# A change to a kernel

A Trainium2 kernel in raw Bass. Each change is traced through the code before it is run; then its result is given, and at the end why.

## The inputs

From the reference program:

~~~python
D_MODEL = 1024
BATCH = 1
SEQ = 512
DEPTH = 1
DEC_BATCH = 8
DEC_SEQ = 1
PAST_LEN = 2048
PAGE_SIZE = 128
HEAD_DIM = 64
HEADS_A = 8
DILATED_CONFIGS = ((128, 1), (512, 4), (2048, 16))
WINDOW_A = 2048
HEADS_B = 8
KV_HEADS_B = 2
GROUP_B = HEADS_B // KV_HEADS_B
WINDOW_B = 128
BLOCK = 128
ROPE_THETA = 10000.0
NORM_EPS = 1e-6
NEG_INF = -1e30
SCALE = HEAD_DIM ** -0.5
WIDTH_A = HEADS_A * HEAD_DIM
WIDTH_B = HEADS_B * HEAD_DIM
KV_WIDTH_B = KV_HEADS_B * HEAD_DIM
IN_WIDTHS = (WIDTH_A, WIDTH_A, WIDTH_A, WIDTH_B, KV_WIDTH_B, KV_WIDTH_B, D_MODEL, D_MODEL)
D_IN = sum(IN_WIDTHS)
SPLIT_POINTS = tuple(int(v) for v in np.cumsum(IN_WIDTHS)[:-1])
N_KEYS = 128
N_EXPERTS = N_KEYS * N_KEYS
PEER_HEADS = 8
PEER_TOPK = 16
PEER_HALF = 128
PEER_QUERY_DIM = 2 * PEER_HALF
PEER_CHUNK = 128
kernel_name = 'hybrid_dilated_swa_peer_step'
_drawn_inputs = setup_inputs
def setup_inputs(seed: int = 0) -> dict:
    key = jax.random.key(seed)
    ks = jax.random.split(key, 20)
    def nrm(k, shape, scale):
        return jax.random.normal(k, shape, jnp.float32) * scale
    win_a = min(WINDOW_A, PAST_LEN)
    win_b = min(WINDOW_B, PAST_LEN)
    return {
        'x_prompt': nrm(ks[0], (BATCH, SEQ, D_MODEL), 1.0),
        'x_sample': nrm(ks[1], (DEC_BATCH, DEC_SEQ, D_MODEL), 1.0),
        'cache_a_k': nrm(ks[2], (DEPTH, DEC_BATCH, win_a, HEADS_A, HEAD_DIM), 1.0),
        'cache_a_v': nrm(ks[3], (DEPTH, DEC_BATCH, win_a, HEADS_A, HEAD_DIM), 1.0),
        'cache_b_k': nrm(ks[4], (DEPTH, DEC_BATCH, win_b, KV_HEADS_B, HEAD_DIM), 1.0),
        'cache_b_v': nrm(ks[5], (DEPTH, DEC_BATCH, win_b, KV_HEADS_B, HEAD_DIM), 1.0),
        'norm_mix': 1.0 + nrm(ks[6], (DEPTH, D_MODEL), 0.1),
        'w_in': nrm(ks[7], (DEPTH, D_MODEL, D_IN), D_MODEL ** -0.5),
        'w_branch_a': nrm(ks[8], (DEPTH, WIDTH_A, D_MODEL), WIDTH_A ** -0.5),
        'w_branch_b': nrm(ks[9], (DEPTH, WIDTH_B, D_MODEL), WIDTH_B ** -0.5),
        'w_out': nrm(ks[10], (DEPTH, D_MODEL, D_MODEL), D_MODEL ** -0.5),
        'sink_b': nrm(ks[11], (DEPTH, HEADS_B), 0.5),
        'norm_ffn': 1.0 + nrm(ks[12], (DEPTH, D_MODEL), 0.1),
        'w_peer_q': nrm(ks[13], (DEPTH, D_MODEL, PEER_HEADS * PEER_QUERY_DIM), D_MODEL ** -0.5),
        'peer_sub_keys': nrm(ks[14], (DEPTH, 2, N_KEYS, PEER_HALF), PEER_HALF ** -0.5),
        'peer_u': nrm(ks[15], (DEPTH, N_EXPERTS, D_MODEL), D_MODEL ** -0.5),
        'peer_v': nrm(ks[16], (DEPTH, N_EXPERTS, D_MODEL), 0.5),
        'norm_final': 1.0 + nrm(ks[17], (D_MODEL,), 0.1),
    }
def setup_inputs(seed=0):
    import zlib
    import numpy as np
    out = dict(_drawn_inputs(seed))
    spreads = {}
    factors = {'sink_b': 7.301}
    for name, (base, spread) in spreads.items():
        noise = np.random.default_rng([zlib.crc32(name.encode()), seed]).standard_normal(out[name].shape)
        drawn = base * np.exp(spread * noise) if base else spread * noise
        out[name] = __import__('jax').numpy.asarray(drawn.astype(out[name].dtype))
    for name, factor in factors.items():
        out[name] = (out[name] * factor).astype(out[name].dtype)
    return out
~~~

## The kernel

This version passes the check below. Parts that the changes do not touch are left out, as marked.

~~~python
import numpy as np
import concourse.bass as bass
from concourse import mybir
from contextlib import ExitStack
P = 128
D = 1024
KO = D // P
SEQ, DEC, PAST = 512, 8, 2048
TILES = SEQ // P
SAMPLE = TILES
ALL = TILES + 1
HD, HA, HB, KVB = 64, 8, 8, 2
NH = HA + HB
WA, WB, WK = HA * HD, HB * HD, KVB * HD
QA, KA, VA, QB, KB, VB = 0, WA, 2 * WA, 3 * WA, 3 * WA + WB, 3 * WA + WB + WK
ZW = 3 * WA + WB + 2 * WK
# ... lines 17 to 20 left out
CHUNK = 512
NK, PH, TOPK = 128, 8, 16
SLOTS = PH * TOPK
# ... lines 24 to 26 left out
RECTS_AT = [(a, na, nb, sum(m * n for _, m, n in RECTS[:i])) for i, (a, na, nb) in enumerate(RECTS)]
CAND = sum(m * n for _, m, n in RECTS)
LOW = -3e38
FAR = 96
QUAD = 4
GATES = 4 * ALL
SLOT0, LAG = 31, 11
G = 2
R = P // G
NHEADS = TILES * PH
ROUNDS = (TILES * SLOTS + DEC) // G
UQ = (TILES * SLOTS + DEC) // QUAD
PROMPT_Q = TILES * SLOTS // QUAD
TILE_Q = SLOTS // QUAD
LAGS_FIRST = {"query": 0, "query_out": 0, "score": 1, "score_out": 1, "lists": 2, "sums": 3, "pick": 4, "spread": 5, "weigh": 5,
              "index": 6}
LAGS = {"query": 0, "query_out": 0, "score": 1, "score_out": 1, "lists": 3, "sums": 4, "pick": 5, "spread": 6, "weigh": 7, "index": 8}
# ... lines 44 to 53 stand in the diff
        t, hd = divmod(i, NH)
        if hd == 0 and t == 0:
            put(x, "gate", 0)
            put(x, "gate", 1)
            put(x, "turned", 0)
            put(x, "gate", 2)
            put(x, "first", 0)
            put(x, "gate", 3)
        elif hd == 0:
# ... lines 63 to 68 stand in the diff
        if i + 4 < GATES:
            put(x, "gate", i + 4)
        if i < DEC:
            put(x, "sample_qk", i)
        elif i == 8:
            put(x, "sample_soft")
        elif i == 9:
            put(x, "sample_norm")
        elif i == 10:
            put(x, "sample_turn")
        elif 11 <= i < 15:
            put(x, "sample_pv", 2 * (i - 11))
            put(x, "sample_pv", 2 * (i - 11) + 1)
        elif i == 15:
            put(x, "sample_own")
    put(SLOT0 + 34, "post", TILES - 1)
    for t, (a, b, c, d, e) in {0: (19, 20, 21, 21, 22), 1: (33, 34, 35, 35, 36), 2: (66, 67, 68, 73, 74),
                               SAMPLE: (68, 69, 70, 75, 76), 3: (70, 71, 72, 77, 78)}.items():
        put(a, "branches", t, 0)
        put(b, "branches", t, 1)
        put(c, "merged", t)
        put(d, "out", t, 0)
        put(e, "out", t, 1)
    for t in range(ALL):
        x = head_at(t, 0)
        put(x - 4 if t else x - 3, "square", t)
        put(x - 2, "norm", t)
        put(x - 1, "hidden", t)
        for h in range(PH):
            x = head_at(t, h)
            for stage, lag in (LAGS if t else LAGS_FIRST).items():
                if t == SAMPLE and stage in ("spread", "index"):
                    continue
                put(x + lag, stage, t, h)
    put(head_at(SAMPLE, PH - 1) + 8, "sample_turn_lists")
    for n in range(NHEADS):
# ... lines 105 to 123 stand in the diff
            head.append(p)
# ... lines 125 to 143 stand in the diff
    where, filled, before, last = [], [], [], {}
    for s in range(slots):
        b = buffers(s)
        where.append(b)
        before.append(last.get(b))
        filled.append(where.count(b))
        last[b] = s
    return where, filled, before
UR, VR = 4, 8
U_AT, U_FILL, U_OLD = ring(TILES * SLOTS + DEC, lambda s: s % UR)
V_AT, V_FILL, V_OLD = ring(TILES * SLOTS + DEC, lambda s: s % VR)
def hybrid_step_kernel(nc, x_p, x_s, cak, cav, cbk, cbv, g_mix, w_in, w_a, w_b, w_o, sink, g_ffn, w_pq, subk,
# ... lines 156 to 162 left out
    with ExitStack() as ctx:
# ... lines 164 to 167 left out
        GT = sb("GT", [P, ALL, 2 * D])
        WR = sb("WR", [P, 16 * D])
        XS = sb("XS", [P, KO * ALL * P])
# ... lines 171 to 175 left out
        gmix = sb("gmix", [P, KO])
# ... lines 177 to 184 left out
        wS = sb("wS", [P, 2, TOPK])
        idG = sb("idG", [P, R])
        oTs = sb("oTs", [P, KO, DEC])
# ... lines 188 to 199 left out
        Z = arena[:, 0:ALL * ZW].rearrange("p (t n) -> p t n", t=ALL)
        KT = arena[:, ALL * ZW:ALL * ZW + KTW].rearrange("p (c n) -> p c n", c=WA // P)
        KBT = arena[:, ALL * ZW + KTW:ALL * ZW + KTW + KBTW].rearrange("p (g n) -> p g n", g=KVB)
        xT = XS[:, :].rearrange("p (k n) -> p k n", k=KO)
        w_ring = [WR[:, i * KO * CHUNK:(i + 1) * KO * CHUNK].rearrange("p (k n) -> p k n", k=KO) for i in range(2)]
        qT = arena[:, SAMPLE * ZW:SAMPLE * ZW + D].rearrange("p (k n) -> p k n", k=KO)
        O = arena[:, SAMPLE * ZW + D:SAMPLE * ZW + 2 * D]
        KD = arena[:, SAMPLE * ZW + 2 * D:SAMPLE * ZW + 2 * D + 4 * HD]
        oT = [Z[:, t, 0:D].rearrange("p (k n) -> p k n", k=KO) for t in range(TILES)]
# ... lines 209 to 215 left out
        SA = WR[:, 8 * D:16 * D]
# ... lines 217 to 219 left out
        qbc = [SA[:, s0 + 3 * WA + i * D:s0 + 3 * WA + (i + 1) * D] for i in range(2)]
        s1 = s0 + 3 * WA + 2 * D
        sS = SA[:, s1:s1 + 5 * 64].rearrange("p (c n) -> p c n", c=5)
        sP = SA[0:64, s1 + 320:s1 + 320 + 640]
# ... lines 224 to 229 stand in the diff
        hidden, resid = gate_a, gate_b
        w_q0 = GT[:, SAMPLE, :].rearrange("p (k n) -> p k n", k=KO)
        wide = [WR[:, j * 2 * D:(j + 1) * 2 * D] for j in range(4)] + [arena[:, ALL * ZW:ALL * ZW + 2 * D], PP[:, :]]
        w_q = [w_q0] + [a.rearrange("p (k n) -> p k n", k=KO) for a in wide]
        w_q7 = [a.rearrange("p (k n) -> p k n", k=4) for a in (arena[:, ALL * ZW + 2 * D:ALL * ZW + 3 * D],
                                                               arena[:, SAMPLE * ZW:SAMPLE * ZW + D])]
        gfin, gffn = Z[:, 3, D:2 * D], GF[:, D:2 * D]
        hnT = XS[:, 0:D].rearrange("p (k n) -> p k n", k=KO)
        qpT = XS[:, D:D + 512].rearrange("p (b c n) -> p b c n", b=2, c=2)
        Ssc = XS[:, D + 512:2 * D].rearrange("p (b c n) -> p b c n", b=2, c=2)
        eF = GF[:, 768:768 + SLOTS]
        topv = GF[:, 896:960].rearrange("p (b c k) -> p b c k", b=2, c=2)
# ... lines 242 to 248 stand in the diff
        junk, yjunk = O, [Z[:, c, VA:VA + CHUNK] for c in range(2)]
        ss, std, rstd = stats[:, 0:5], stats[:, 5:10], stats[:, 10:15]
        nm, den, rden, es = stats[:, 16:32], stats[:, 32:48], stats[:, 48:64], stats[:, 64:72]
# ... lines 252 to 256 left out
        bank = [ctx.enter_context(nc.psum_tensor(f"bank{i}", [P, CHUNK], f32)) for i in range(8)]
        acc = [bank[6:8], bank[2:4]]
        S = {}
# ... lines 260 to 264 left out
        for n in ("x_in", "const_in", "w_in0", "w_in1", "ab_in0", "ab_in1", "out_in0", "out_in1", "wq0_in", "gffn_in", "gfin_in",
                  "x_zero", "copies", "stat", "std", "rstd", "xs", "rot", "rot_s", "probs", "pv", "onorm", "merged",
                  "dve", "kvzero", "q_out", "kv_in0", "kv_in1", "q_in0", "q_in1", "v_in0", "v_in1", "v_in2",
                  "qk", "sP", "sE", "sW", "sO", "sT", "hn", "hstat", "hstd", "u_used", "v_used", "gelu", "w", "diag",
                  "ystat", "ysum", "ystd", "y_out", "gexp_in", "gexp", "chosen", "listed", "gated", "y_ready", "hn_out",
                  "id_in", "es_in", "es_out", "sg", "swm", "tT", "kd", "eps", "g_out", "ga_in", "gb_in",
                  "eV", "vi", "wS", "copies_b"):
# ... lines 272 to 274 left out
        wq_in = [sem(f"wq_in{h}") for h in range(PH)]
        x_again_in = [sem(f"x_again{t}") for t in range(ALL)]
# ... lines 277 to 282 left out
        w_o_v = w_o.rearrange("(k p) n -> p k n", p=P)
        w_pq_v = w_pq.rearrange("(k p) n -> p k n", p=P)
        CHUNK_AT = [QA, KA, VA, QB] + [ZW + c * CHUNK for c in range(4)]
        XLOADS, CONSTS = 16 * ALL, 16 * 14
        Z_ORDER = (SAMPLE, 0, 1, 2, 3)
        def misc_bank(*item):
            return 4 + MISC[item] % 2
        def filled(eng, *item):
            eng.wait_ge(full[misc_bank(*item)], MISC0 + MISC[item] // 2 + 1)
            return bank[misc_bank(*item)]
# ... lines 293 to 301 left out
        def _(sp):
# ... lines 303 to 305 left out
            sp.dma_start(GT[0:DEC, SAMPLE, 0:D], x_s).then_inc(S["x_in"], 16)
# ... lines 307 to 309 left out
            sp.dma_start(w_ring[0], w_in_v[:, :, 0:CHUNK]).then_inc(S["w_in0"], 16)
# ... lines 311 to 318 left out
            def chunk(c):
                sp.dma_start(w_ring[c % 2], w_in_v[:, :, CHUNK_AT[c]:CHUNK_AT[c] + CHUNK]).then_inc(S[f"w_in{c % 2}"], 16)
            def past(k, landed, ca, cb, b):
                sp.dma_start(k[:, 0:WA], ca[b, PAST - P:PAST, :]).then_inc(landed, 16)
                sp.dma_start(k[0:FAR, WA:2 * WA], ca[b, PAST - CHUNK:PAST - P:4, :]).then_inc(landed, 16)
                sp.dma_start(k[0:FAR, 2 * WA:3 * WA], ca[b, 0:PAST - CHUNK:16, :]).then_inc(landed, 16)
# ... lines 325 to 330 left out
            sp.wait_ge(full[2 + SAMPLE], 1)
# ... lines 332 to 342 left out
            sp.dma_start(q_scratch[:, 0:WA], Z[0:DEC, SAMPLE, QA:QA + WA]).then_inc(S["q_out"], 16)
            sp.dma_start(q_scratch[:, WA:WA + WB], Z[0:DEC, SAMPLE, QB:QB + WB]).then_inc(S["q_out"], 16)
            sp.dma_start(aks[:, PAST - 1, :], Z[0:DEC, SAMPLE, KA:KA + WA]).then_inc(S["q_out"], 16)
            sp.dma_start(avs[:, PAST - 1, :], Z[0:DEC, SAMPLE, VA:VA + WA]).then_inc(S["q_out"], 16)
            sp.dma_start(bks[:, P - 1, :], Z[0:DEC, SAMPLE, KB:KB + WK]).then_inc(S["q_out"], 16)
            sp.dma_start(bvs[:, P - 1, :], Z[0:DEC, SAMPLE, VB:VB + WK]).then_inc(S["q_out"], 16)
# ... lines 349 to 354 left out
            for t in range(TILES):
                sp.wait_ge(S["rot"], t + 1)
                rows = slice(t * P, (t + 1) * P)
                sp.dma_start(akp[rows, :], Z[:, t, KA:KA + WA]).then_inc(stored[t], 16)
                sp.dma_start(avp[rows, :], Z[:, t, VA:VA + WA]).then_inc(stored[t], 16)
                if t == TILES - 1:
                    sp.dma_start(bkp, Z[:, t, KB:KB + WK]).then_inc(stored[t], 16)
                    sp.dma_start(bvp, Z[:, t, VB:VB + WK]).then_inc(stored[t], 16)
            for b in range(2, DEC):
                if b in (3, 7):
                    filled(sp, "gate", 4 if b == 3 else 9, 0)
# ... lines 366 to 371 left out
            for b in range(DEC):
                if b >= 3:
                    sp.wait_ge(S["sO"], b - 2)
# ... lines 375 to 379 left out
            def branch_weights(batch, c):
                if batch == 0:
                    filled(sp, "gate", GATES - 1 - (1 - c) * ALL, 0)
                else:
                    filled(sp, "out", BATCHES[batch - 1][-1], c, 0)
                cols = slice(c * CHUNK, (c + 1) * CHUNK)
# ... lines 386 to 393 stand in the diff
                h = n % PH
                sp.dma_start(w_q0, w_pq_v[:, :, 2 * h * P:(2 * h + 2) * P]).then_inc(S["wq0_in"], 16)
            def x_again(t):
                sp.wait_ge(S["merged"], 2 * MIX_ORDER[t] + 2)
                n = P if t < TILES else DEC
                sp.dma_start(gate_b[t][0:n, :], x_p[t * P:(t + 1) * P, :] if t < TILES else x_s).then_inc(x_again_in[t], 16)
            def kept_weights(h):
# ... lines 401 to 445 stand in the diff
            filled(sp, "out", 3, 1, 0)
            kept_weights(3)
            kept_weights(4)
# ... lines 449 to 454 left out
            sp.dma_start(hn_scratch, hidden[SAMPLE][0:DEC, :]).then_inc(S["hn_out"], 16)
            answer(2)
            sp.wait_ge(S["hn_out"], 16)
            filled(sp, "query", SAMPLE, PH - 1, 0)
# ... lines 459 to 462 left out
            sp.dma_start(y_s, resid[SAMPLE][0:DEC, :]).then_inc(S["y_out"], 16)
# ... lines 464 to 469 left out
        def _(pool):
            nc.gpsimd.memset(GT[:, SAMPLE, 0:D], 0.0).then_inc(S["x_zero"], 1)
# ... lines 472 to 493 left out
            def fetch_u(s):
# ... lines 495 to 498 left out
                if s == 0:
                    filled(pool, "out", 0, 1, 0)
                if U_OLD[s] is not None:
                    pool.wait_ge(S["u_used"], U_OLD[s] + 1)
                pool.nop(nofuse=True)
# ... lines 504 to 510 stand in the diff
                    pool.wait_ge(S["v_used"], V_OLD[s] // G + 1)
                pool.nop(nofuse=True)
                gather(V[V_AT[s]], pv, expert_v(s), v_landed[V_AT[s]])
            for pieces in PLAN:
                for piece in pieces:
                    if piece[0] == "quad":
                        q = piece[1]
# ... lines 518 to 524 stand in the diff
        def _(act):
            act.wait_ge(S["x_in"], XLOADS)
            act.wait_ge(S["eps"], 1)
            for t in range(ALL):
# ... lines 529 to 532 left out
            for m in range(ALL):
                act.wait_ge(full[2 + m], 1)
                nc.scalar.activation(Z[:, m, KB:KB + 2 * WK], bank[2 + m][:, 0:2 * WK], ACT.Copy).then_inc(free[2 + m], 1)
            for c in range(4):
                for m in Z_ORDER:
                    act.wait_ge(full[2 + m], 2 + c)
                    nc.scalar.activation(Z[:, m, CHUNK_AT[c]:CHUNK_AT[c] + CHUNK], bank[2 + m][:, :], ACT.Copy)\
                        .then_inc(free[2 + m], 1)
            def evac(dst, *item, blocks=4, cols=P):
                b = filled(act, *item)
                nc.scalar.activation(dst, b[:, 0:blocks * P].rearrange("p (k n) -> p k n", n=P)[:, :, 0:cols], ACT.Copy)\
                    .then_inc(free[misc_bank(*item)], 1)
            def exp_scores(t, hd):
                n = (t + 1) * P if hd < HA else min(t + 1, 2) * P
# ... lines 547 to 549 left out
            def turn_out(t, hd):
                n = (t + 1) * P if hd < HA else min(t + 1, 2) * P
# ... lines 552 to 561 left out
            def regroup(dst, src, done):
                for j in range(G):
                    for e in range(G):
                        last = nc.scalar.activation(dst[R * e:R * e + R, j:TOPK:G], src[R * j:R * j + R, e:TOPK:G], ACT.Copy)
                last.then_inc(done, 1)
            for pieces in PLAN:
                for stage, *at in pieces:
                    if stage == "quad" and at[0] == UQ:
# ... lines 570 to 573 left out
                    elif stage == "spread":
                        t, h = at
                        n = PH * t + h
                        act.wait_ge(S["chosen"], n + 1)
                        if n >= 2:
                            act.wait_ge(S["vi"], n - 1)
                        regroup(eV[:, n % 2, :], eF[:, h * TOPK:(h + 1) * TOPK], S["eV"])
                    elif stage == "turn_w":
# ... lines 582 to 588 stand in the diff
                        b = filled(act, "gate", at[0], 0)
                        nc.scalar.activation(GT[:, m, c * CHUNK:(c + 1) * CHUNK], b[:, :], ACT.Sigmoid)\
                            .then_inc(free[misc_bank("gate", at[0], 0)], 1)
                    elif stage == "turned":
# ... lines 593 to 599 left out
                    elif stage == "first":
                        exp_scores(at[0], 0)
                        exp_scores(at[0], 1)
                    elif stage == "att":
# ... lines 604 to 607 left out
                    elif stage == "end":
# ... lines 609 to 623 left out
                    elif stage == "sample_turn":
                        b = filled(act, "sample_turn", 0)
                        nc.scalar.activation(sPT, b[:, 0:320].rearrange("p (c n) -> p c n", c=5), ACT.Copy)\
                            .then_inc(free[misc_bank("sample_turn", 0)], 1)
                    elif stage == "merged":
                        n = P if at[0] < TILES else DEC
                        evac(mT[at[0]][:, 0:4, 0:n], "merged", at[0], 0, cols=n)
                        evac(mT[at[0]][:, 4:8, 0:n], "merged", at[0], 1, cols=n)
                    elif stage == "square":
# ... lines 633 to 635 left out
                        if t == 1:
                            filled(act, "query", 0, PH - 1, 0)
# ... lines 638 to 643 left out
                    elif stage == "query_out":
                        t, h = at
                        evac(qpT[:, h % 2, :, :], "query", t, h, 0, blocks=2)
                    elif stage == "score_out":
                        t, h = at
                        n = PH * t + h
# ... lines 650 to 657 left out
                    elif stage == "finish" and at[1] == 0:
                        t = at[0]
                        n, b = (P if t < TILES else DEC), acc[t % 2]
                        act.wait_ge(S["v_used"], SLOTS // G * (t + 1) if t < TILES else ROUNDS)
# ... lines 662 to 670 left out
        def _(pe):
            pe.wait_ge(S["id_in"], 32)
            def transpose_x(m):
                pe.wait_ge(S["xs"], m + 1)
                for half in range(2):
                    if m:
                        pe.wait_ge(free[half], m)
# ... lines 678 to 680 left out
                    last.then_inc(full[half], 1)
            transpose_x(0)
            for m in range(ALL):
# ... lines 684 to 688 left out
                for k in range(KO):
                    last = nc.tensor.matmul(bank[2 + m][:, 0:2 * WK], xT[:, k, m * P:(m + 1) * P], w_ring[1][:, k, 0:2 * WK],
                                            start=(k == 0), stop=(k == KO - 1))
                last.then_inc(full[2 + m], 1)
            for c in range(4):
                pe.wait_ge(S[f"w_in{c % 2}"], 16 * (c // 2 + 1 + c % 2))
                for m in Z_ORDER:
                    pe.wait_ge(free[2 + m], 1 + c)
                    for k in range(KO):
                        last = nc.tensor.matmul(bank[2 + m][:, :], xT[:, k, m * P:(m + 1) * P], w_ring[c % 2][:, k, :],
                                                start=(k == 0), stop=(k == KO - 1))
# ... lines 700 to 709 left out
            def span(t, hd):
                return (0, t + 1) if hd < HA else (max(t - 1, 0), t + 1)
            def score(t, hd):
                lo, hi = span(t, hd)
                h = hd % 8
                r = slice(HD * (h % 2), HD * (h % 2) + HD)
                pe.wait_ge(free[hd % 2], nth(t, hd))
                keys = KT[r, h // 2, lo * P:hi * P] if hd < HA else KBT[r, h // 4, lo * P:hi * P]
# ... lines 718 to 727 left out
            def values(t, hd):
# ... lines 729 to 735 left out
                at = VA + h * HD if hd < HA else VB + (h // 4) * HD
                for k in range(hi - lo):
                    last = nc.tensor.matmul(bank[i][:, h * HD:(h + 1) * HD], PrT[:, hd % 2, k * P:(k + 1) * P],
                                            Z[:, lo + k, at:at + HD], start=(k == 0), stop=(k == hi - lo - 1))
                last.then_inc(S["pv"], 1)
            def sampled(b):
# ... lines 742 to 749 left out
                                         v[:, c * WA + pair * P:c * WA + (pair + 1) * P],
                                         sPT[:, c, b * 8:b * 8 + 8], start=(c == 0), stop=(c == 2))
                for c in range(2):
                    last = nc.tensor.matmul(bank[6][:, 256 + b * 8:256 + b * 8 + 8], v[:, 3 * WA + c * WK:3 * WA + (c + 1) * WK],
# ... lines 754 to 760 stand in the diff
                b, n = acc[t % 2], (P if t < TILES else DEC)
                if v % TILE_Q == 0:
                    if t == 0:
                        pe.wait_ge(free[6], 7)
# ... lines 765 to 772 left out
                    for c in range(2):
                        nc.tensor.matmul(b[c][0:n, :], ident[0:n, 0:n], resid[t][0:n, c * CHUNK:(c + 1) * CHUNK],
                                         start=True, stop=False, skip_group_check=True)
                if t == SAMPLE:
                    pe.wait_ge(S["swm"], 1)
                    for j in range(QUAD):
                        s = QUAD * v + j
                        pe.wait_ge(v_landed[V_AT[s]], 16 * V_FILL[s])
                        for c in range(2):
                            last = nc.tensor.matmul(b[c][0:n, :], WM[:, s - TILES * SLOTS, :], V[V_AT[s]][:, c * CHUNK:(c + 1) * CHUNK],
                                                    start=False, stop=s == TILES * SLOTS + DEC - 1, skip_group_check=True)
# ... lines 784 to 790 stand in the diff
                        pe.wait_ge(v_landed[V_AT[s]], 16 * V_FILL[s])
# ... lines 792 to 798 stand in the diff
            for pieces in PE_PLAN:
                for stage, *at in pieces:
                    if stage == "quad":
                        quad(at[0])
                    elif stage == "gate":
# ... lines 804 to 806 left out
                        for k in range(KO):
                            last = nc.tensor.matmul(b[:, :], xT[:, k, m * P:(m + 1) * P], w_ring[c % 2][:, k, :],
                                                    start=(k == 0), stop=(k == KO - 1))
                        last.then_inc(landed, 1)
                    elif stage == "turned":
# ... lines 812 to 814 left out
                        transposes(Z[:, t, QA:QA + WA], 4, "turned", t, 0)
                        transposes(Z[:, t, KA:KA + WA], 4, "turned", t, 1)
                        transposes(Z[:, t, QB:QB + WB], 4, "turned", t, 2)
                        transposes(KD, 2, "turned", t, 3)
                    elif stage == "first":
# ... lines 820 to 825 left out
                    elif stage == "att":
# ... lines 827 to 832 left out
                    elif stage == "end":
                        values(at[0], NH - 1)
                    elif stage == "post":
                        t = at[0]
                        pe.wait_ge(S["onorm"], 2 * t + 2)
                        transposes(O[:, 0:CHUNK], 4, "post", t, 0)
                        transposes(O[:, CHUNK:D], 4, "post", t, 1)
# ... lines 840 to 859 left out
                    elif stage == "branches":
                        t, c = at
                        n = P if t < TILES else DEC
                        pe.wait_ge(S[f"ab_in{c}"], 32 * (BATCH[t] + 1))
                        if t == SAMPLE:
# ... lines 865 to 869 left out
                        for br in range(2):
                            b, landed = take("branches", t, c, br)
                            for k in range(4):
                                last = nc.tensor.matmul(b[0:n, :], outs[:, 4 * br + k, :], w_mix[c][:, 4 * br + k, :],
                                                        start=(k == 0), stop=(k == 3))
                            last.then_inc(landed, 1)
                    elif stage == "merged":
# ... lines 877 to 879 left out
                        for half in range(2):
                            b, landed = take("merged", t, half)
                            for k in range(4):
                                col = (4 * half + k) * P
                                last = nc.tensor.transpose(b[:, k * P:k * P + n], gate_a[t][0:n, col:col + P], ident[0:n, 0:n])
                            last.then_inc(landed, 1)
                    elif stage == "out":
                        t, c = at
                        n = P if t < TILES else DEC
                        pe.wait_ge(S[f"out_in{c}"], 16 * (BATCH[t] + 1))
                        emptied(pe, "merged", t, 0)
# ... lines 891 to 897 stand in the diff
                        t = at[0]
                        pe.wait_ge(S["hn"], t + 1)
                        transposes(hidden[t][:, 0:CHUNK], 4, "hidden", t, 0)
# ... lines 901 to 916 stand in the diff
                    elif stage == "score":
                        t, h = at
                        emptied(pe, "query", t, h, 0)
# ... lines 920 to 923 left out
                    elif stage == "sample_turn_lists":
                        pe.wait_ge(S["gated"], ALL * PH)
                        for i, src in enumerate((eF, gate_all[:, SAMPLE % 2, :])):
# ... lines 927 to 929 left out
        def _(dve):
# ... lines 931 to 940 left out
            for t in range(ALL):
                V_.tensor_scalar(GT[:, t, D:2 * D], GT[:, t, 0:D], rstd[:, t:t + 1], None, ALU.mult).then_inc(S["xs"], 1)
            dve.wait_ge(S["id_in"], 32)
            for m in range(ALL):
                for half in range(2):
                    dve.wait_ge(full[half], m + 1)
                    V_.tensor_tensor(xT[:, 4 * half:4 * half + 4, m * P:(m + 1) * P],
                                     bank[half][:, :].rearrange("p (k n) -> p k n", k=4),
                                     gmix[:, 4 * half:4 * half + 4].unsqueeze(2).to_broadcast([P, 4, P]), ALU.mult)\
                        .then_inc(free[half], 1)
            for e in range(G):
                mark(V_.tensor_copy(idG[R * e:R * e + R, :], ident[R * e:R * e + R, R * e:R * e + R]))
            dve.wait_ge(S["const_in"], CONSTS)
            mark(V_.tensor_scalar(nsink[:, :], nsink[:, :], -1.0, None, ALU.mult))
            mark(V_.tensor_scalar(nsink_bh[:, :], nsink_bh[:, :], -1.0, None, ALU.mult))
            def rotate(t):
                dve.wait_ge(free[2 + t], 5)
                for src, heads in ((QA, 2 * HA), (QB, HB + KVB)):
                    z = Z[:, t, src:src + heads * HD].rearrange("p (h d) -> p h d", d=HD)
# ... lines 960 to 963 left out
                    mark(V_.tensor_tensor(a, z, rope[:, t, 0:1, :].to_broadcast([P, heads, HD]), ALU.mult))
                    mark(V_.tensor_tensor(b[:, :, 0:H], z[:, :, H:HD], rope[:, t, 1:2, 0:H].to_broadcast([P, heads, H]), ALU.mult))
                    mark(V_.tensor_tensor(b[:, :, H:HD], z[:, :, 0:H], rope[:, t, 1:2, H:HD].to_broadcast([P, heads, H]), ALU.mult))
# ... lines 967 to 969 left out
                dve.sem_inc(S["rot_s" if t == SAMPLE else "rot"], 1)
# ... lines 971 to 973 left out
            def scored(t, hd):
                lo, hi = (0, t + 1) if hd < HA else (max(t - 1, 0), t + 1)
                n = (hi - lo) * P
                mask = maskA[:, 4 * P - n:4 * P] if hd < HA else maskB[:, 2 * P - n:2 * P]
# ... lines 978 to 984 left out
            def normalise(t, br):
                hs = slice(8 * br, 8 * br + 8)
                if br:
                    for i in range(2):
                        dve.wait_ge(free[i], nth(t, NH - 2 + i) + 1)
                    mark(V_.tensor_tensor(es, nm[:, 8:16], nsink[:, :], ALU.subtract))
                    settle()
                    dve.sem_inc(S["es_in"], 1)
                    dve.wait_ge(S["es_out"], t + 2)
                    mark(V_.tensor_tensor(den[:, 8:16], den[:, 8:16], es, ALU.add))
                    settle()
                else:
                    dve.wait_ge(S["probs"], NH * t + 8)
                    if t:
                        filled(dve, "post", t - 1, 0)
                        filled(dve, "post", t - 1, 1)
                mark(V_.reciprocal(rden[:, hs], den[:, hs]))
                settle()
                dve.wait_ge(S["pv"], NH * t + 8 * br + 8)
                i, _ = values_at(t, br)
                V_.tensor_tensor(O[:, br * CHUNK:(br + 1) * CHUNK].rearrange("p (h d) -> p h d", d=HD),
                                 bank[i][:, :].rearrange("p (h d) -> p h d", d=HD),
                                 rden[:, hs].unsqueeze(2).to_broadcast([P, 8, HD]), ALU.mult).then_inc(S["onorm"], 1)
                dve.wait_ge(S["onorm"], 2 * t + br + 1)
                dve.sem_inc(free[i], 1)
# ... lines 1010 to 1044 left out
            def sample_norm():
# ... lines 1046 to 1051 left out
                V_.tensor_scalar(sP[:, 0:384], sP[:, 0:384], rden_s[0:64, 0:1], None, ALU.mult).then_inc(S["sW"], 1)
                V_.tensor_scalar(sP[:, 384:640], sP[:, 384:640], rden_s[0:64, 1:2], None, ALU.mult).then_inc(S["sW"], 1)
            def sample_own():
                dve.wait_ge(S["sO"], DEC)
# ... lines 1056 to 1092 left out
            def sums(t, h):
# ... lines 1094 to 1104 left out
                for a, na, nb, at in RECTS_AT:
                    mark(V_.tensor_tensor(ce[:, h % 2, at:at + na * nb].rearrange("p (a b) -> p a b", a=na),
                                          top[:, 0, a:a + na].unsqueeze(2).to_broadcast([P, na, nb]),
                                          top[:, 1:2, 0:nb].to_broadcast([P, na, nb]), ALU.add))
# ... lines 1109 to 1111 left out
                V_.tensor_tensor(gexp[:, h % 2, :], best[:, h % 2, :], best[:, h % 2, 0:1].to_broadcast([P, TOPK]), ALU.subtract)\
                    .then_inc(S["gexp_in"], 1)
            def pick(t, h):
# ... lines 1115 to 1117 left out
                mark(V_.tensor_tensor(eq[:, :, :], iota[:, :].unsqueeze(1).to_broadcast([P, TOPK, CAND]),
                                      bposf[:, :].unsqueeze(2).to_broadcast([P, TOPK, CAND]), ALU.is_equal))
                settle()
                mark(V_.tensor_tensor(eq[:, :, :], eq[:, :, :], ce[:, h % 2:h % 2 + 1, :].to_broadcast([P, TOPK, CAND]), ALU.mult))
# ... lines 1122 to 1128 left out
            def weigh(t, h):
                n = PH * t + h
# ... lines 1131 to 1133 left out
                V_.tensor_scalar(gate_all[:, t % 2, h * TOPK:(h + 1) * TOPK], gexp[:, h % 2, :], grec[:, h % 2:h % 2 + 1], None,
                                 ALU.mult).then_inc(S["gated"], 1)
            def quad(q):
                for j in range(QUAD):
                    s = q * QUAD + j
                    if q >= UQ:
# ... lines 1140 to 1142 left out
                    if q < PROMPT_Q:
                        V_.scalar_tensor_tensor(u, u, 1.0, hidden[q // TILE_Q], ALU.mult, ALU.mult,
                                                accum_out=dots[:, s // TOPK % 4, s % TOPK:s % TOPK + 1]).then_inc(S["u_used"], 1)
                    else:
                        b = s - TILES * SLOTS
                        dve.wait_ge(hb_in[b], 16)
                        V_.scalar_tensor_tensor(u, u, 1.0, hbc[b], ALU.mult, ALU.mult,
                                                accum_out=sdots[:, 0, b:b + 1]).then_inc(S["u_used"], 1)
                if q == UQ + 1:
# ... lines 1152 to 1154 left out
                    V_.tensor_tensor(WM[:, :, :].rearrange("p a b -> p (a b)")[:, 0:64:9], sdots[:, 1, :], gateT[:, :], ALU.mult)\
                        .then_inc(S["swm"], 1)
            def index(t, h):
                n = PH * t + h
                dve.wait_ge(S["eV"], n + 1)
                if t >= 2:
                    dve.wait_ge(S["v_used"], (SLOTS * (t - 2) + TOPK * (h + 1)) // G)
                V_.tensor_copy(eVu[t % 2][:, h * TOPK:(h + 1) * TOPK], eV[:, n % 2, :]).then_inc(S["vi"], 1)
            def weights(n):
                dve.wait_ge(S["gelu"], n + 1)
                dve.wait_ge(S["gated"], n + 1)
                if n == 8:
                    dve.wait_ge(stored[3], 64)
                if n >= 16:
                    dve.wait_ge(S["wS"], n - 15)
# ... lines 1170 to 1182 stand in the diff
                    if stage == "quad":
                        quad(at[0])
                    elif stage == "index":
                        index(*at)
                    elif stage == "wq":
                        weights(*at)
                    elif stage == "diag":
                        diagonals(*at)
                    elif stage == "turned":
                        t = at[0]
                        if t:
                            filled(dve, "turned", t - 1, 3)
                        for c in range(2):
                            V_.tensor_copy(KD.rearrange("p (g c d) -> p g c d", g=KVB, c=2)[:, :, c, :],
                                           Z[:, t, KB:KB + WK].rearrange("p (g d) -> p g d", g=KVB)).then_inc(S["kd"], 1)
                    elif stage == "first":
                        scored(at[0], 0)
# ... lines 1200 to 1209 stand in the diff
                        sample_qk(at[0])
                    elif stage == "sample_soft":
                        sample_soft()
                    elif stage == "sample_norm":
# ... lines 1214 to 1216 left out
                    elif stage == "branches":
                        t, c = at
                        n = P if t < TILES else DEC
                        ga, gb = (g[t][0:n, c * CHUNK:(c + 1) * CHUNK] for g in (gate_a, gate_b))
                        if t == SAMPLE:
                            dve.wait_ge(S["ga_in"], 16)
                            dve.wait_ge(S["gb_in"], 16)
                        for br, g in enumerate((ga, gb)):
                            b = filled(dve, "branches", t, c, br)
                            V_.tensor_tensor(g, g, b[0:n, :], ALU.mult).then_inc(free[misc_bank("branches", t, c, br)], 1)
                        emptied(dve, "branches", t, c, 0)
                        emptied(dve, "branches", t, c, 1)
                        V_.tensor_tensor(ga, ga, gb, ALU.add).then_inc(S["merged"], 1)
                    elif stage == "out":
# ... lines 1231 to 1233 left out
                        b = filled(dve, "out", t, c, 0)
                        r = resid[t][0:n, c * CHUNK:(c + 1) * CHUNK]
                        V_.tensor_tensor(r, r, b[0:n, :], ALU.add).then_inc(free[misc_bank("out", t, c, 0)], 1)
                    elif stage == "norm":
# ... lines 1238 to 1243 left out
                        V_.scalar_tensor_tensor(hidden[t], resid[t], hrstd, gffn, ALU.mult, ALU.mult).then_inc(S["hn"], 1)
# ... lines 1245 to 1252 left out
                    elif stage == "sample_turn_lists":
                        for i, dst in enumerate((idxT, gateT)):
                            b = filled(dve, "sample_turn_lists", i)
                            V_.tensor_copy(dst[:, :], b[:, 0:DEC]).then_inc(S["tT"], 1)
                    elif stage == "finish" and at[1] == 1:
# ... lines 1258 to 1261 left out
                    elif stage == "finish" and at[1] == 2:
# ... lines 1263 to 1269 left out
                        for c in range(2):
                            ins = V_.scalar_tensor_tensor(resid[t][0:n, c * CHUNK:(c + 1) * CHUNK], b[c][0:n, :], yrstd[0:n, :],
                                                          gfin[0:n, c * CHUNK:(c + 1) * CHUNK], ALU.mult, ALU.mult)
# ... lines 1273 to 1327 left out
~~~

## The check

Each version is built for the chip and then run in the instruction-level simulator with its race detector on. The run must end, and the outputs must be finite and agree with the reference within bounds. A version can fail by a data race, a semaphore race, a deadlock, NaN or inf, wrong values, a read of memory that it has not written, or a refusal by the build. The simulator fills memory that was never written with NaN and refuses most reads of bytes that still belong to an earlier tile.

## Change 1, to the kernel above

~~~diff
--- before.py
+++ after.py
@@ -44,10 +44,10 @@
 def head_at(t, h):
     return 26 + 3 * h if t == 0 else SLOT0 + 24 * t + 3 * h
 def layout():
-    plan = [[] for _ in range(SLOT0 + UQ + LAG + 6)]
+    plan = [[] for _ in range(SLOT0 + UQ + LAG + 7)]
     def put(x, *piece):
         plan[x].append(piece)
-    for q in range(UQ + LAG):
+    for q in range(UQ + LAG + 1):
         put(SLOT0 + q, "quad", q)
     for i in range(TILES * NH):
         x = i
@@ -63,6 +63,8 @@
             put(x, "turned", t)
             put(x, "post", t - 1)
             put(x, "first", t)
+        if hd == HA + 1:
+            put(x, "half", t)
         put(x, "att", t, hd)
         if hd == NH - 1:
             put(x, "end", t)
@@ -105,19 +107,19 @@
         put(SLOT0 + 4 * n + 4, "gelu", n)
         put(SLOT0 + 4 * n + 6, "wq", n)
         put(SLOT0 + 4 * n + LAG - 3, "turn_w", n)
-        for half in range(2):
-            put(SLOT0 + 4 * n + 2 * half + LAG - 1, "diag", n, half)
+        for j in range(4):
+            put(SLOT0 + 4 * n + j + LAG - 1, "diag", n, j)
     for t in range(TILES):
         for i in range(3):
-            put(SLOT0 + (t + 1) * TILE_Q + LAG + (2 * i if t + 1 < TILES else i), "finish", t, i)
+            put(SLOT0 + (t + 1) * TILE_Q + LAG + 1 + (2 * i if t + 1 < TILES else i), "finish", t, i)
     for i in range(3):
-        put(SLOT0 + UQ + LAG + i, "finish", SAMPLE, i)
+        put(SLOT0 + UQ + LAG + 1 + i, "finish", SAMPLE, i)
     return plan
 PLAN = layout()
 BIG = ("gate", "branches", "out", "query")
 USES = {"gate": 1, "turned": 4, "post": 2, "sample_soft": 2, "sample_turn": 1, "branches": 2, "merged": 2, "out": 1,
         "hidden": 2, "query": 1, "score": 1, "sample_turn_lists": 2}
-def tensor_order(pieces):
+def tensor_order(pieces, beside):
     head, rest, uses = [], [], 0
     for p in pieces:
         if p[0] in BIG and uses + USES[p[0]] <= 2 and not any(r[0] in ("turned", "post", "merged", "hidden") for r in pieces):
@@ -125,19 +127,22 @@
             uses += USES[p[0]]
         else:
             rest.append(p)
+    if beside:
+        rest.sort(key=lambda p: 1 if p[0] == "quad" else 0)
     return head + rest
 FIRST = {"quad": 0, "gelu": 1, "turn_w": 1, "wq": 1, "diag": 1, "index": 1, "square": 1}
-def other_order(pieces):
-    return sorted(pieces, key=lambda p: FIRST.get(p[0], 2))
-PE_PLAN = [tensor_order(pieces) for pieces in PLAN]
-PLAN = [other_order(pieces) for pieces in PLAN]
+ATT = ("first", "att", "end")
+def other_order(pieces, beside):
+    return sorted(pieces, key=lambda p: 3 if beside and p[0] in ATT else FIRST.get(p[0], 2))
+PE_PLAN = [tensor_order(pieces, x >= SLOT0) for x, pieces in enumerate(PLAN)]
+PLAN = [other_order(pieces, x >= SLOT0) for x, pieces in enumerate(PLAN)]
 MISC = {}
 for _pieces in PE_PLAN:
     for _piece in _pieces:
         for _j in range(USES.get(_piece[0], 0)):
             MISC[_piece + (_j,)] = len(MISC)
 MISC0 = 5
-BATCHES = ((0,), (1,), (2, SAMPLE, 3))
+BATCHES = ((0, 1), (2, SAMPLE, 3))
 BATCH = {t: i for i, ts in enumerate(BATCHES) for t in ts}
 MIX_ORDER = {t: i for i, t in enumerate((0, 1, 2, SAMPLE, 3))}
 def ring(slots, buffers):
@@ -224,6 +229,7 @@
         sPT = SA[:, s0:s0 + 320].rearrange("p (c n) -> p c n", c=5)
         vals = kv + [SA[:, s0 + 320:s0 + 320 + KVW]]
         w_mix = w_ring
+        w_out = WR[:, 8 * D:16 * D].rearrange("p (k n) -> p k n", k=KO)
         mT = oT + [KD[:, 0:KO * DEC].rearrange("p (k n) -> p k n", k=KO)]
         gate_a = [GT[:, t, 0:D] for t in range(TILES)] + [Z[:, 1, 0:D]]
         gate_b = [GT[:, t, D:2 * D] for t in range(TILES)] + [Z[:, 2, D:2 * D]]
@@ -242,7 +248,7 @@
         topi = GF[:, 960:1024].bitcast(u32).rearrange("p (b c k) -> p b c k", b=2, c=2)
         U = [XS[:, (2 + j) * D:(3 + j) * D] for j in range(3)] + [Z[:, 0, 0:D]]
         V = [WR[:, (8 + j) * D:(9 + j) * D] for j in range(8)]
-        diag = [Z[:, j, QB:QB + 8 * R].rearrange("p (s c) -> p s c", s=8) for j in range(2)]
+        diag = [Z[:, j // 2, QB + j % 2 * 4 * R:QB + (j % 2 + 1) * 4 * R].rearrange("p (s c) -> p s c", s=4) for j in range(4)]
         wq = [Z[:, 2 + n // 8, 2 * D + n % 8 * TOPK:2 * D + (n % 8 + 1) * TOPK] for n in range(16)]
         eVu = [Z[:, t, 2 * D:2 * D + SLOTS].bitcast(u32) for t in range(2)]
         hbc = [WR[:, j * D:(j + 1) * D] for j in range(DEC)]
@@ -386,8 +392,12 @@
                 sp.dma_start(w_mix[c][:, 0:4, :], w_a_v[:, :, cols]).then_inc(S[f"ab_in{c}"], 16)
                 sp.dma_start(w_mix[c][:, 4:8, :], w_b_v[:, :, cols]).then_inc(S[f"ab_in{c}"], 16)
             def out_weights(batch, c):
-                filled(sp, "branches", BATCHES[batch][-1], c, 1)
-                sp.dma_start(w_mix[c], w_o_v[:, :, c * CHUNK:(c + 1) * CHUNK]).then_inc(S[f"out_in{c}"], 16)
+                if batch == 0:
+                    sp.wait_ge(S["sO"], DEC)
+                else:
+                    filled(sp, "branches", BATCHES[batch][-1], c, 1)
+                cols = slice(c * CHUNK, (c + 1) * CHUNK)
+                sp.dma_start(w_mix[c] if batch else w_out[:, :, cols], w_o_v[:, :, cols]).then_inc(S[f"out_in{c}"], 16)
             def query_weights(n):
                 if n:
                     filled(sp, "query", (n - 1) // PH, (n - 1) % PH, 0)
@@ -401,45 +411,38 @@
                 sp.dma_start(w_q[h], w_pq_v[:, :, 2 * h * P:(2 * h + 2) * P]).then_inc(wq_in[h], 16)
             branch_weights(0, 0)
             branch_weights(0, 1)
+            out_weights(0, 0)
+            out_weights(0, 1)
             emptied(sp, "gate", GATES - ALL, 0)
             sp.dma_start(g_scratch, GT[0:DEC, SAMPLE, :]).then_inc(S["g_out"], 16)
             sp.wait_ge(S["g_out"], 16)
             query_weights(0)
-            out_weights(0, 0)
-            out_weights(0, 1)
             x_again(0)
-            branch_weights(1, 0)
-            branch_weights(1, 1)
             query_weights(1)
             query_weights(2)
             query_weights(3)
-            out_weights(1, 0)
-            out_weights(1, 1)
             x_again(1)
             query_weights(4)
-            branch_weights(2, 0)
-            branch_weights(2, 1)
+            branch_weights(1, 0)
+            branch_weights(1, 1)
             sp.dma_start(gate_a[SAMPLE][0:DEC, :], g_scratch[:, 0:D]).then_inc(S["ga_in"], 16)
             for n in range(5, PH + 5):
                 query_weights(n)
             sp.wait_ge(S["onorm"], 2 * TILES)
+            kept_weights(5)
+            kept_weights(6)
             sp.dma_start(gate_b[SAMPLE][0:DEC, :], g_scratch[:, D:2 * D]).then_inc(S["gb_in"], 16)
             sp.wait_ge(stored[3], 64)
             sp.dma_start(gfin, g_fin.partition_broadcast(P)).then_inc(S["gfin_in"], 16)
-            x_again(2)
-            query_weights(PH + 5)
-            x_again(SAMPLE)
-            query_weights(PH + 6)
-            out_weights(2, 0)
-            out_weights(2, 1)
-            x_again(3)
-            kept_weights(5)
-            kept_weights(6)
             for half in range(2):
                 sp.dma_start(w_q7[half], w_pq_v[:, 4 * half:4 * half + 4, 14 * P:16 * P]).then_inc(wq_in[7], 16)
-            query_weights(PH + 7)
-            filled(sp, "query", 1, PH - 1, 0)
+            filled(sp, "query", 1, 4, 0)
             kept_weights(0)
+            x_again(2)
+            x_again(SAMPLE)
+            out_weights(1, 0)
+            out_weights(1, 1)
+            x_again(3)
             filled(sp, "out", 3, 0, 0)
             kept_weights(1)
             kept_weights(2)
@@ -504,7 +507,7 @@
                 gather(U[U_AT[s]], pu, expert(s), u_landed[U_AT[s]])
             def fetch_v(s):
                 if s == 0:
-                    pool.wait_ge(S["sO"], DEC)
+                    filled(pool, "out", 1, 1, 0)
                 if s < TILES * SLOTS and s % TOPK == 0:
                     pool.wait_ge(S["vi"], s // TOPK + 1)
                 if V_OLD[s] is not None:
@@ -518,7 +521,7 @@
                         if q < UQ:
                             for j in range(QUAD):
                                 fetch_u(q * QUAD + j)
-                        if q >= LAG:
+                        if LAG <= q < UQ + LAG:
                             for j in range(QUAD):
                                 fetch_v((q - LAG) * QUAD + j)
         @block.scalar
@@ -582,7 +585,7 @@
                         n = at[0]
                         act.wait_ge(S["w"], n + 1)
                         if n >= 2:
-                            act.wait_ge(S["diag"], 2 * n - 2)
+                            act.wait_ge(S["diag"], 4 * n - 4)
                         regroup(wS[:, n % 2, :], wq[n % 16], S["wS"])
                     elif stage == "gate":
                         c, m = at[0] // ALL, Z_ORDER[at[0] % ALL]
@@ -754,7 +757,7 @@
                                             sPT[:, 3 + c, b * 8:b * 8 + 8], start=(c == 0), stop=(c == 1))
                 last.then_inc(S["sO"], 1)
             def quad(q):
-                v = q - LAG
+                v = q - LAG - 1
                 if not 0 <= v < UQ:
                     return
                 t = v // TILE_Q
@@ -784,7 +787,7 @@
                         if j % G == G - 1:
                             last.then_inc(S["v_used"], 1)
                     return
-                pe.wait_ge(S["diag"], v // 2 + 1)
+                pe.wait_ge(S["diag"], v + 1)
                 for first in range(0, QUAD, G):
                     for j in range(G):
                         s = QUAD * v + first + j
@@ -792,7 +795,7 @@
                     for c in range(2):
                         for j in range(G):
                             s = QUAD * v + first + j
-                            last = nc.tensor.matmul(b[c][R * j:R * j + R, :], diag[v // 2 % 2][:, s % 8, :],
+                            last = nc.tensor.matmul(b[c][R * j:R * j + R, :], diag[v % 4][:, s % 4, :],
                                                     V[V_AT[s]][:, c * CHUNK:(c + 1) * CHUNK],
                                                     start=False, stop=s % SLOTS >= SLOTS - G, skip_group_check=True)
                     last.then_inc(S["v_used"], 1)
@@ -891,7 +894,7 @@
                         emptied(pe, "merged", t, 1)
                         b, landed = take("out", t, c, 0)
                         for k in range(KO):
-                            last = nc.tensor.matmul(b[0:n, :], mT[t][:, k, 0:n], w_mix[c][:, k, :],
+                            last = nc.tensor.matmul(b[0:n, :], mT[t][:, k, 0:n], w_mix[c][:, k, :] if BATCH[t] else w_out[:, k, c * CHUNK:(c + 1) * CHUNK],
                                                     start=(k == 0), stop=(k == KO - 1))
                         last.then_inc(landed, 1)
                     elif stage == "hidden":
@@ -901,16 +904,17 @@
                         transposes(hidden[t][:, CHUNK:D], 4, "hidden", t, 1)
                     elif stage == "query":
                         t, h = at
-                        if t <= 1:
+                        ring = PH * t + h < PH + 5
+                        if ring:
                             pe.wait_ge(S["wq0_in"], 16 * (PH * t + h + 1))
-                        elif t == 2:
+                        elif t <= 2:
                             pe.wait_ge(wq_in[h], 16 if h < PH - 1 else 32)
                         emptied(pe, "hidden", t, 0)
                         emptied(pe, "hidden", t, 1)
                         b, landed = take("query", t, h, 0)
                         for c in range(2):
                             for k in range(KO):
-                                weights = w_q0[:, k, :] if t <= 1 else w_q[h][:, k, :] if h < PH - 1 else w_q7[k // 4][:, k % 4, :]
+                                weights = w_q0[:, k, :] if ring else w_q[h][:, k, :] if h < PH - 1 else w_q7[k // 4][:, k % 4, :]
                                 last = nc.tensor.matmul(b[:, c * P:(c + 1) * P], weights[:, c * P:(c + 1) * P], hnT[:, k, :],
                                                         start=(k == 0), stop=(k == KO - 1))
                         last.then_inc(landed, 1)
@@ -1170,13 +1174,13 @@
                 h = n % PH
                 V_.tensor_tensor(wq[n % 16], gelus[:, n % 4, :], gate_all[:, n // PH % 2, h * TOPK:(h + 1) * TOPK], ALU.mult)\
                     .then_inc(S["w"], 1)
-            def diagonals(n, half):
-                m = 2 * n + half
+            def diagonals(n, j):
+                v = 4 * n + j
                 dve.wait_ge(S["wS"], n + 1)
-                if m >= 2:
-                    dve.wait_ge(S["v_used"], 8 * (m - 1) // G)
-                V_.tensor_tensor(diag[m % 2], idG[:, :].unsqueeze(1).to_broadcast([P, 8, R]),
-                                 wS[:, n % 2, 8 * half:8 * half + 8].unsqueeze(2).to_broadcast([P, 8, R]), ALU.mult)\
+                if v >= 4:
+                    dve.wait_ge(S["v_used"], QUAD * (v - 3) // G)
+                V_.tensor_tensor(diag[v % 4], idG[:, :].unsqueeze(1).to_broadcast([P, 4, R]),
+                                 wS[:, n % 2, 4 * j:4 * j + 4].unsqueeze(2).to_broadcast([P, 4, R]), ALU.mult)\
                     .then_inc(S["diag"], 1)
             for pieces in PLAN:
                 for stage, *at in pieces:
@@ -1200,10 +1204,10 @@
                         scored(at[0], 1)
                     elif stage == "att":
                         t, hd = at
-                        if hd == HA + 1:
-                            normalise(t, 0)
                         if hd + 2 < NH:
                             scored(t, hd + 2)
+                    elif stage == "half":
+                        normalise(at[0], 0)
                     elif stage == "end":
                         normalise(at[0], 1)
                     elif stage == "sample_qk":
~~~

### Trace

1. The diff, hunk by hunk.
- `layout`: plan length becomes SLOT0+UQ+LAG+7, with one more quad entry.
- A new piece `half` goes at hd == 9, ahead of `att`.
- `diag` goes from two halves to four pieces per n. `finish` moves one slot later.
- `tensor_order` puts `quad` last where x >= SLOT0. `other_order` gives `first`, `att`, `end` key 3 there. `BATCHES` becomes two batches.
- `w_out` is a view of WR[8D:16D]. `diag` becomes four buffers in Z[:, 0:2, QB..].
- SP weight loads are reordered. Batch 0 out weights wait on `sO`.
- Pool: `fetch_v` starts after `out` 1,1, and its range is capped.
- ACT: the `diag` wait becomes 4n-4.
- PE: v = q-LAG-1, the diag wait is v+1, the diag index is v%4, `out` reads `w_out`, and `query` uses the ring up to item 12.
- DVE: `diagonals(n, j)`; `normalise(t, 0)` moves to `half`.

2. Plan bounds. UQ = 520/4 = 130. Length is 31+130+11+7 = 179. The last quad is q=141, in slot 172. `finish` SAMPLE falls in slots 173, 174, 175, inside the plan. The PE quad at q=141 gives v=129, the last. Pool with q=141 would give fetch_v(520 and up), but `LAG <= q < UQ + LAG` stops it at 140. Closed.

3. Do the four diag buffers stay safe? R=64, so j=0,1 cover Z[:,0,1536:2048] and j=2,3 cover Z[:,1,1536:2048], the same bytes as before. diag v is written in slot 31+v+10 and read by PE in slot 31+v+12. Reuse waits `QUAD * (v - 3) // G` = 2(v-3). PE adds two `v_used` per quad, so quads 0..v-4 give exactly that. For v=4 it waits 2 (quad 0), and for v=127 it waits 248 (quads 0..123). The PE wait `S["diag"] >= v+1` fits one increment per piece. Closed.

4. wS reuse. `regroup` for n waits diag >= 4n-4 = 4(n-1), which are all pieces through n-2. For n=2 that is 4, all pieces of n=0, the last in slot 31+13=44; turn_w(2) is in slot 31+8+8=47. Closed.

5. w_out and V share WR[8D:16D]. The SA region also holds the sample buffers, so `out_weights(0, c)` waits `S["sO"], DEC`. V slot 0 is loaded after `filled(pool, "out", 1, 1, 0)`, the last reader of `w_out` in batch {0, 1}. That piece is in slot 36, while fetch_v(0) is in slot 42. Closed. Query ring: items 0..12 use wq0, and SP issues query_weights 0..12, matching `ring` < 13.

6. The new ordering. Does moving `first`, `att`, `end` behind everything on ACT and DVE, while PE keeps them early, close a cycle? The slots to look at are those >= 31 holding attention pieces: 31..63. Tile starts are x = 32 (t=2) and x = 48 (t=3), because `x = i`.

7. Contents of slot 32. From the attention loop: turned(2), post(1), first(2), att(2,0). `head_at(0, 2)` = 26+6 = 32, and `LAGS_FIRST` has query 0 and query_out 0, so query(0,2) and query_out(0,2) are here too. sums(0,1) is at 29+3 = 32 and index(0,0) at 32. Quad q=1 is here.

8. PE order for slot 32. `query` is in BIG, but `not any(r[0] in ("turned", ...))` is false because turned(2) is in the slot. So query(0,2) goes to `rest`. The sort only moves `quad` to the end and is stable, giving: turned, post, first, att(2,0), query(0,2), quad. The query was put by the later loop, so it stands after att.

9. ACT order for slot 32. `query_out` is not in FIRST, so its key is 2. `first` and `att` have key 3 because x=32 >= 31. ACT therefore runs turned, then query_out(0,2), then first(2), att(2,0). Before the change all had key 2 and stability kept `first` and `att` ahead of query_out.

10. ACT query_out calls `evac(..., "query", t, h, 0, blocks=2)`, whose first act is `filled(act, ...)`. That waits for PE's query(0,2) to increment `full` of its misc bank. ACT cannot reach `exp_scores(2, 0)` until then, since its instructions stay in program order.

11. Does PE reach query(0,2) without `exp_scores(2, 0)`? The body of PE `att` (827-832) is left out, but the printed pieces constrain it. `end` issues only values(15), so the transposes of the probabilities and the scores of heads 2..15 belong to the `att` pieces. DVE att(2,0) does `scored(t, hd + 2)`, head 2. `score` puts head 2 in bank hd%2 = 0 after `pe.wait_ge(free[hd % 2], nth(t, hd))`. The turn of head 0 needs `exp_scores(2, 0)`, which ACT runs only in `first`.

12. Could DVE or a neighbour supply it? DVE's part of `first` has no exponential; that is ACT's alone, in `exp_scores(at[0], 0)`. PE is in-order for these. So PE att(2,0) waits on ACT first(2), ACT waits at query_out(0,2), and that needs PE query(0,2), which stands behind PE att(2,0). The cycle does not depend on timing.

13. Is the same shape repeated? In slot 48, score(0,7) is at 27+21 = 48 with score_out(0,7), and PE runs `score` after att(3,0), so it would stick there as well. In the end slots 31, 47 and 63: slot 31 has only spread among ACT's key-2 pieces; slot 47 has query(0,7), which goes into `head` ahead of att; slot 63 has no query or score. Those are clean. Slot 16 is below 31 and unsorted.

14. `half` on DVE: normalise(t,0) needs pv 16t+8, which values(7) in PE att hd=8 gives one slot earlier. Closed.

15. Weighing. The buffers, counters and rings of the retiming agree. The ordering does not: the cycle at slot 32 is met on every schedule and precedes the first V gather and diag use. The only unseen part is the body of PE `att`, and its dependence follows from the neighbouring pieces. The forecast is a hang.

Verdict before the run: it deadlocks (chance of passing: 7 in 100).

### Result

The version deadlocked.

~~~text
DeadlockException: Deadlock detected!
simulate(): machine quiescent with 10 timeline(s) still parked — deadlock:
  Core 0: PE waits for ACT, ACT waits for PE.
  Core 0: PE is stuck at I-8077 (EventSemaphore, just before kernel.py:729): probs (Sem135) is 32 and must be >= 33. ACT I-5968 (Activation, kernel.py:551) would add 1, but comes 1 instruction after I-5966, where ACT is stuck; 31 more instructions would add to it.
  Core 0: ACT is stuck at I-5966 (Activation, kernel.py:546): full5 (Sem105) is 31 and must be >= 32. PE I-8102 (Matmult, kernel.py:918) would add 1, but comes 22 instructions after I-8077, where PE is stuck; 62 more instructions would add to it.
  Core 0: SP is stuck at I-254 (DMACopy, kernel.py:405): full5 (Sem105) is 31 and must be >= 32. PE I-8102 (Matmult, kernel.py:918) would add 1, but comes 22 instructions after I-8077, where PE is stuck; 62 more instructions would add to it.
  Core 0: DVE is stuck at I-11921 (EventSemaphore, just before kernel.py:986): full0 (Sem100) is 22 and must be >= 23. PE I-8082 (Matmult, kernel.py:721) would add 1, but comes 4 instructions after I-8077, where PE is stuck; 14 more instructions would add to it.
  Core 0: PL is stuck at I-436 (EventSemaphore, just before kernel.py:487): u_used (Sem158) is 8 and must be >= 9. DVE I-11924 (TensorScalarPtr, kernel.py:1148) would add 1, but comes 3 instructions after I-11921, where DVE is stuck; 511 more instructions would add to it.
~~~

## Trying a fix

Steps 8 to 12 found it: PE at I-8077 lacks probs 33 from ACT's exp_scores, which stands behind ACT I-5966, waiting for full5 32 from PE I-8102, query(0,2). The same inversion exists for score in slots 33 to 48 and hidden(1) in slot 54.

~~~diff
--- before.py
+++ after.py
@@ -129,5 +129,5 @@
             rest.append(p)
     if beside:
-        rest.sort(key=lambda p: 1 if p[0] == "quad" else 0)
+        rest.sort(key=lambda p: 2 if p[0] == "quad" else 1 if p[0] in ATT else 0)
     return head + rest
 FIRST = {"quad": 0, "gelu": 1, "turn_w": 1, "wq": 1, "diag": 1, "index": 1, "square": 1}
~~~

PE now runs query, score, hidden and merged before first, att and end, as ACT and DVE do, with quad still last. turned still precedes first, and post needs only the preceding slot's end. MISC keeps its numbering, because attention pieces have no USES entry. The remaining risk is a left-out wait or a buffer race in the new weight loads or the four diagonals that the early hang concealed; the printed counts fit. Chance of passing: 85 in 100.

The patched version passed the check.

The patched version was not run on a chip; its pass in the simulator shows that the cycle is gone. The patch cures it, but reorders more than slots 32 and 48 and gives up PE's early attention there. "The same inversion exists" is true of the order only: `exp_scores(2, 1)` belongs to `first` in slot 32, so slots 33 to 45 and 54 likely close no cycle, a guess at PE's left-out `att`.

## Why change 1 failed

The rule comes from the code and the message: each engine runs its pieces in program order, so two engines must not put mutually dependent pieces in opposite orders.

Before the change every such ACT piece had key 2, and the stable sort kept `first` ahead of `query_out`. Unrepaired, a chip would hang too: the Trainium skill names unsatisfiable semaphore waits as a cause of hangs.

The trace in hindsight. The forecast of a hang was right. Steps 8 to 12 decided it, and the cycle they name holds. Step 15 goes too far in calling the body of PE `att` the only unseen part, since lines 718 to 727 on PE and the rest of `exp_scores` (lines 547 to 549) are left out too. Step 11 inferred the left-out body of PE `att`; the message settles that PE waits there for `probs` and that the score DVE needs comes after. Step 14 also rests on left-out lines; the patched version keeps `half`, so that doubt is settled in the simulator. Step 13 named a second cycle at slot 48, which the failing run never reached; in the patched version PE runs `score` ahead of `first` and `att` there.

To carry over. When a change re-sorts the pieces of a slot differently on two engines, compare both orders in every slot so re-sorted, above all where one holds a start piece such as `first`, whose result another engine needs within that same slot.
